# A change to a kernel

A Trainium2 kernel in raw Bass. Each change is traced through the code before it is run; then its result is given, and at the end why.

## The inputs

From the reference program:

~~~python
D_MODEL = 1024
BATCH = 1
SEQ = 512
DEPTH = 1
GRID_W = 64
CTX_LEN = 256
EPS = 1e-6
NA_HEADS = 8
HEAD_DIM = 64
NA_WIDTH = NA_HEADS * HEAD_DIM
NA_ROWS = 8
NA_COLS = 16
ROPE_THETA = 10000.0
SSD_HEADS = 8
SSD_HEAD_DIM = 64
SSD_WIDTH = SSD_HEADS * SSD_HEAD_DIM
SSD_GROUPS = 2
SSD_STATE = 128
SSD_CONV = 3
SSD_CHUNK = 128
GN = SSD_GROUPS * SSD_STATE
XBC_WIDTH = SSD_WIDTH + 2 * GN
MIX_WIDTH = NA_WIDTH + SSD_WIDTH
IN_WIDTH = 3 * NA_WIDTH + SSD_WIDTH + XBC_WIDTH + 2 * SSD_HEADS
D_FF = 2816
FFN_CONV = 3
DEPTH_2 = 2
N_META = 16
ATT_BLOCK = 128
ATT_HEADS = 16
ATT_HEAD_DIM = 64
DN_HEADS = 8
DN_HEAD_DIM = 128
DN_CONV = 4
DN_CHUNK = 64
FFN_DIM = 2816
N_ATTN_LAYERS = (DEPTH_2 + 1) // 2
N_DN_LAYERS = DEPTH_2 // 2
ATT_HD = ATT_HEADS * ATT_HEAD_DIM
DN_HD = DN_HEADS * DN_HEAD_DIM
ATT_IN = 4 * ATT_HD + ATT_HEADS
DN_IN = 4 * DN_HD + 2 * DN_HEADS
NEG = -1e30
_drawn_inputs = setup_inputs
def setup_inputs(seed=0):
    out = dict(first_inputs(seed))
    for name, value in second_inputs(seed + 1).items():
        if name != "x":
            out[name + "_2"] = value
    return out
def setup_inputs(seed=0):
    import zlib
    import numpy as np
    out = dict(_drawn_inputs(seed))
    spreads = {}
    factors = {'rpb': 3.511, 'ssd_conv_b': 7.49, 'ssd_d': 4.266, 'ffn_conv_b': 8.0}
    for name, (base, spread) in spreads.items():
        noise = np.random.default_rng([zlib.crc32(name.encode()), seed]).standard_normal(out[name].shape)
        drawn = base * np.exp(spread * noise) if base else spread * noise
        out[name] = __import__('jax').numpy.asarray(drawn.astype(out[name].dtype))
    for name, factor in factors.items():
        out[name] = (out[name] * factor).astype(out[name].dtype)
    return out
~~~

## The kernel

This version passes the check below. Parts that the changes do not touch are left out, as marked.

~~~python
from contextlib import ExitStack
import numpy as np
import concourse.bass as bass
from concourse import mybir
F = mybir.dt.float32
R = mybir.dt.float32r
ALU = mybir.AluOpType
ACT = mybir.ActivationFunctionType
AX = mybir.AxisListType
D = 1024
KD = D // 128
S = 512
# ... lines 13 to 22 left out
NRAW = 3
NSPLIT = 2
# ... lines 25 to 50 left out
class Queue:
# ... lines 52 to 59 left out
    def dma(self, out, src, landed, *deps):
# ... lines 61 to 63 left out
    def play(self, eng):
        seen = {}
        def flat(x):
            if x is None:
                return
            if isinstance(x, tuple) and len(x) == 2 and isinstance(x[1], int):
                yield x
                return
            for y in x.values() if isinstance(x, dict) else x:
                yield from flat(y)
# ... lines 74 to 83 left out
        self.t, self.free = t, ()
def program(nc, io, stop=None):
    ctx = ExitStack()
    with ctx:
        nsem = [0]
        def sem():
            nsem[0] += 1
            return ctx.enter_context(nc.semaphore(f"s{nsem[0]}"))
        def landing():
            return [sem(), 0]
        def sbt(stack, name, shape, dt=F):
            return stack.enter_context(nc.sbuf_tensor("t_" + name, shape, dt))
        PE, AC, DV, PO, SP = (Queue(sem()) for _ in range(5))
        def now():
            return [(q.sem, q.n) for q in (PE, AC, DV, PO)]
        banks = [Bank(ctx.enter_context(nc.psum_tensor(f"ps{i}", [128, 512], F))) for i in range(8)]
        ring = [0]
        def take():
            for _ in range(8):
                b = banks[ring[0] % 8]
                ring[0] += 1
                if b.free is not None:
                    break
            assert b.free is not None, "every bank still has to be read"
            wait, b.free = b.free, None
            return b, wait
        def mm(out, lhsT, rhs, start, stop_, *deps, sig=False):
            return PE(lambda e: e.matmul(out, lhsT, rhs, start=start, stop=stop_), *deps, sig=sig)
        def tr(out, src, ident, *deps, sig=False):
            return PE(lambda e: e.transpose(out, src, ident), *deps, sig=sig)
        def act(out, src, fn, *deps, **kw):
            return AC(lambda e: e.activation(out, src, fn, **kw), *deps)
        def tt(q, out, a, b, op, *deps):
            return q(lambda e: e.tensor_tensor(out, a, b, op), *deps)
        def ts(q, out, a, s1, s2, op0, op1, *deps):
            if s2 is None:
                return q(lambda e: e.tensor_scalar(out, a, s1, None, op0), *deps)
            return q(lambda e: e.tensor_scalar(out, a, s1, s2, op0, op1), *deps)
# ... lines 122 to 127 left out
        def recip(out, src, *deps):
            return DV(lambda e: e.reciprocal(out, src), *deps)
        def negmax(out, src, *deps):
            return DV(lambda e: e.tensor_reduce(out, src, AX.X, ALU.max, negate=True), *deps)
        def running(out, one, src, *deps):
            return DV(lambda e: e.tensor_tensor_scan(out, one, src, 0.0, MUL, ADD), *deps)
        MUL, ADD, SUB = ALU.mult, ALU.add, ALU.subtract
        xT = sbt(ctx, "xT", [128, KD, L])
        cst = sbt(ctx, "cst", [128, NCST])
        vec = sbt(ctx, "vec", [128, NCOL])
        mod = sbt(ctx, "mod", [128, 48, 2])
# ... lines 139 to 144 stand in the diff
        rstd = sbt(ctx, "rstd", [128, S + CT + 4])
        sqb = [sbt(ctx, f"sqb{i}", [128, S + CT + 4]) for i in range(2)]
        def C(name, p=128, w=128):
            return cst[0:p, CSTAT[name]:CSTAT[name] + w]
        def col(name, i=0, n=1):
            a = COL[name][0] + i
            return vec[:, a:a + n]
        cst_in = SP.dma(cst[:, :], io["cst"], landing())
        vec_in = SP.dma(vec[:, :], io["vec"], landing())
# ... lines 154 to 161 stand in the diff
            for g0, gn in GROUPS:
# ... lines 163 to 170 stand in the diff
        cols_of(io["attn_in"], [D * j + 128 * p for p in range(8) for j in range(4)])
        cols_of(io["attn_out"], chunks(0, D))
        ffn_of(io["up2a"], io["down2a"])
        cols_of(io["dn_in"], [4112 - 128])
        for g in range(2):
            cols_of(io["dn_in"], [D * j + 512 * g + 128 * e for e in range(4) for j in range(3)])
        cols_of(io["dn_in"], chunks(3 * D, D))
        for k0 in (0, 4):
            cols_of(io["dn_out"], chunks(0, D), k0, 4)
        ffn_of(io["up2b"], io["down2b"])
        raw_landed = [landing() for _ in range(NRAW)]
        raw_free = [None] * NRAW
# ... lines 183 to 189 stand in the diff
            while at["dma"] <= min(i, len(panels) - 1):
                j = at["dma"]
                s = j % NRAW
                _, w, k0, kc, c0 = panels[j]
# ... lines 194 to 213 stand in the diff
        def flush(before=len(panels)):
            while later and later[0][0] < before:
                later.pop(0)[1]()
        behind = []
        def tick():
            for _ in range(len(behind)):
                g = behind.pop(0)
                went = next(g, None)
                if went is not None:
                    behind.append(g)
                if went:
                    return
        def drain():
            while behind:
                tick()
        def of(ready, k):
            return ready[k] if isinstance(ready, dict) else ready
        def gemm(n_chunks, kc, act_h, act_l, spans, consume, ready, keep=1, every=0):
# ... lines 232 to 248 stand in the diff
        sq_free = [None, None]
        nsq = [0]
        class Squares:
            def __init__(self, n, chunks):
                step = L // 2 if n == L else 512
                self.n, self.chunks, self.c = n, chunks, 0
                self.spans = [(t, min(step, n - t)) for t in range(0, n, step)]
                self.banks = [take() for _ in self.spans]
            def square(self, a, *deps):
                i = nsq[0] % 2
# ... lines 259 to 261 left out
            def add(self, i, q):
                for (b, wait), (t0, tn) in zip(self.banks, self.spans):
                    self.tok = mm(b.t[:, 0:tn], C("ones"), sqb[i][:, t0:t0 + tn], self.c == 0,
                                  self.c == self.chunks - 1, q, wait if self.c == 0 else None, sig=True)
# ... lines 266 to 274 left out
        def rstd_of(src, n, deps, scale, dst):
            sums = Squares(n, len(src))
            for c, a in enumerate(src):
                sums.square(a, of(deps, c))()
            return sums.root(scale, dst, [of(deps, c) for c in range(len(src))], now())
        def halves(h, l, src, bias, *deps, q=None):
            q = q or DV
            if bias is None:
                a = act(h, src, ACT.Copy, *deps)
                return [a, tt(q, l, src, h.bitcast(F), SUB, a, *deps)]
            a = act(h, src, ACT.Identity, *deps, bias=bias, scale=1.0)
            return [a, stt(DV, l, src, bias, h.bitcast(F), ADD, SUB, a, *deps)]
        def normed_chunk(c, a, n, gain, shift, h, l, rs, *deps):
# ... lines 288 to 291 left out
            sq_free[i] = halves(h, l, t, shift, x, *deps, q=PO if c % 2 else DV)
            return sq_free[i]
        def normed(src, n, gain, shift, h, l, deps, r, after):
            return {c: normed_chunk(c, a, n, gain(c), shift(c) if shift else None, h(c), l(c), rstd[:, 0:n], r,
                                    of(deps, c), after) for c, a in enumerate(src)}
        def last16(name, hh_, hl_, spans, tiles, ready, stack, deps):
# ... lines 298 to 300 left out
            def keep_last(m, bs, tok):
                for b, (t0, tn) in zip(bs, spans):
                    b.free = act(x[96:128, t0:t0 + tn], b.t[96:128, 0:tn], ACT.Copy, tok, deps)
                    done.append(b.free)
            gemm(1, KD, hh_, hl_, lambda m: spans, keep_last, ready)
            b, wait = take()
            at_id = CSTAT["ident"] + 96
            for i, t0 in enumerate(tiles):
# ... lines 309 to 311 left out
        def softplus(out, x, tmp, *deps):
            a, b, c = tmp
            t = ts(DV, a, x, -1.0, None, MUL, None, *deps)
            t = tt(DV, a, a, x, ALU.min, t, *deps)
            t = act(b, a, ACT.Exp, t)
            t = ts(DV, a, b, 1.0, None, ADD, None, t)
            t2 = act(c, a, ACT.Ln, t)
            t = ts(DV, a, a, -1.0, None, ADD, None, t, t2)
            t3 = ts(DV, out, a, 0.0, None, ALU.is_equal, None, t, *deps)
            t = tt(DV, a, a, out, ADD, t3)
            t = recip(a, a, t)
            t4 = tt(DV, c, c, out, ADD, t2, t3)
            t = tt(DV, a, a, c, MUL, t, t4)
            t = tt(DV, a, a, b, MUL, t)
            t5 = ts(DV, c, x, 0.0, None, ALU.max, None, t, *deps)
            return tt(DV, out, a, c, ADD, t, t5)
        def to_features(dst, src, rows, deps, n=512):
            toks = []
            for c0 in range(0, KD, 4):
                b, wait = take()
                for j in range(4):
                    t = tr(b.t[:, j * rows:(j + 1) * rows], src[0:rows, (c0 + j) * 128:(c0 + j + 1) * 128],
                           C("ident", rows, rows), wait, deps, sig=(j == 3))
                view = b.t[:, 0:4 * rows].rearrange("p (j n) -> p j n", j=4)
                b.free = act(dst(c0), view, ACT.Copy, t)
# ... lines 337 to 339 left out
        s1 = ExitStack()
# ... lines 341 to 355 left out
        cs = small[:, 0:16].rearrange("p (c j) -> p c j", j=2)
        comes = [(io["x"][0, 128 * i:128 * i + 128, :], 128, xT, NM + 128 * i) for i in range(4)]
        comes += [(io["ctx"][0, 128 * i:128 * i + 128, :], 128, ctxT, 128 * i) for i in range(2)]
        comes.append((io["meta"], NM, xT, 0))
        come_in = [SP.dma(xin[i][0:n, :], src, landing()) for i, (src, n, _, _) in enumerate(comes)]
# ... lines 361 to 363 left out
        def bring(i, src, *deps):
            ada_in[ADA[i]] = SP.dma(src.rearrange("p (k n) -> p k n", k=KD), panel_of(io["ada_w"], 0, KD, 128 * ADA[i]),
# ... lines 366 to 369 left out
        for i, (_, n, dst, t0) in enumerate(comes):
            toks = to_features(lambda c: dst[:, c:c + 4, t0:t0 + n], xin[i], n, [come_in[i], cst_in])
            x_ready.extend(toks)
            bring(7 + i, xin[i], toks)
        t = act(cs[:, :, 0], col("c", 0, 8), ACT.Silu, vec_in)
        cs_ready = act(cs[:, :, 1], col("c_ctx", 0, 8), ACT.Silu, vec_in)
        def modulation(m, w, wtok):
            b, wait = take()
            for k in range(KD):
                t = mm(b.t[:, 0:2], w[:, k, :], cs[:, k, :], k == 0, k == KD - 1, wtok, cs_ready, wait,
                       sig=(k == KD - 1))
            b.free = ts(DV, mod[:, m, :], b.t[:, 0:2], col("ada_b", m), None, ADD, None, t, vec_in)
            mod_tok[m] = b.free
            return t
        mod_tok = {}
# ... lines 385 to 393 left out
        for i, m in enumerate(ADA):
            read = modulation(m, slots[i % 14].rearrange("p (k n) -> p k n", k=KD), ada_in[m])
            if i < 2:
                bring(14 + i, slots[i], read)
            if m < SC1:
                c = m
                g = ts(DV, gain1[:, 0:2, c], mod[:, SC1 + c, :], 1.0, col("norm1_w", c), ADD, MUL, mod_tok[SC1 + c])
                h_x[c] = normed_chunk(c, xl[c], S, gain1[:, 0, c:c + 1], mod[:, c, 0:1], hh[:, c, 0:S], hl[:, c, 0:S],
                                      rs_x, r, g, mod_tok[c])
                h_c[c] = normed_chunk(c + 1, ctxT[:, c, :], CT, gain1[:, 1, c:c + 1], mod[:, c, 1:2],
                                      hh[:, c, S:S + CT], hl[:, c, S:S + CT], rs_c, r, g, mod_tok[c])
# ... lines 405 to 417 stand in the diff
        cosr, sinr = xbc[:, 0, 0:S], xbc[:, 1, 0:S]
        qs = [xbc[:, 2 + i, 0:S] for i in range(2)]
        rt = [xbc[:, 4 + i, 0:S] for i in range(2)]
        cos_in = SP.dma(cosr, io["rope"][0], landing(), mod_a)
        sin_in = SP.dma(sinr, io["rope"][1], landing(), mod_a)
        both = [(0, S), (S, CT)]
        qs_free, rt_free = [None, None], [None, None]
        qk_ready, v_tok = [], []
        nq = [0]
        def permuted(dst):
# ... lines 428 to 430 left out
        def roped(dst, b, tok):
            i = nq[0] % 2
            nq[0] += 1
            a = act(qs[i], b.t[:, :], ACT.Copy, tok, qs_free[i], after_s0)
            b.free = a
            def rest():
                b2, wait = take()
                t = mm(b2.t[:, :], C("rope"), qs[i], True, True, a, wait, cst_in, sig=True)
# ... lines 439 to 441 left out
                t3 = tt(DV, permuted(dst), natural(qs[i]), natural(rt[i]), ADD, t1, t2)
                qs_free[i] = rt_free[i] = t3
                qk_ready.append(t3)
            put_off(rest)
        def take_q(m, bs, tok):
            roped(qT[:, m, :], bs[0], tok)
        def take_k(m, bs, tok):
            roped(kT[:, m, 0:S], bs[0], tok)
            bs[1].free = act(kT[:, m, S:S + CT], bs[1].t[:, 0:CT], ACT.Copy, tok, after_s0)
            qk_ready.append(bs[1].free)
        def take_v(m, bs, tok):
            bs[0].free = act(permuted(vT[:, m, 0:S]), natural(bs[0].t[:, :]), ACT.Copy, tok, after_s0)
            bs[1].free = act(vT[:, m, S:S + CT], bs[1].t[:, 0:CT], ACT.Copy, tok, after_s0)
            v_tok.extend([bs[0].free, bs[1].free])
# ... lines 456 to 458 left out
        flush()
# ... lines 460 to 464 left out
        t = tt(DV, sp_t[3][:, :].rearrange("p (c h) -> p c h", h=16),
               bv, col("dt_bias", 0, 16).unsqueeze(1).broadcast_to([128, 6, 16]), ADD, tok, after_v)
        b.free = t
# ... lines 468 to 474 left out
        for i, t0 in enumerate(V_AT):
            b, wait = take()
            for m in range(4):
                t = tr(b.t[:, 128 * m:128 * m + 128], vT[:, m, t0:t0 + 128], C("ident"), wait, v_tok, sig=(m == 3))
            b.free = act(V[:, i, :], b.t[:, :], ACT.Copy, t, dt_done)
# ... lines 480 to 482 left out
        NSC = 3
        sco = [sbt(sc, f"sco{i}", [128, 512]) for i in range(NSC)]
# ... lines 485 to 489 left out
        mask_in = SP.dma(mask[:, :, :], io["namask"].rearrange("p (j n) -> p j n", j=4), landing(), dt_done)
# ... lines 491 to 495 left out
        sco_free, pts_free = [dt_done] * NSC, [V_ready, V_ready]
        st = {}
        def na_rel(h):
            rel_free[0] = SP.dma(rel, io["rpb"][h], rel_landed, rel_free[0])
        na_rel(0)
        na_done = []
        def na_scores(i):
# ... lines 503 to 505 left out
            bias_tok[j] = tt(PO, bias[:, j, :], rel[:, x0:x0 + 256], mask[:, j, :], ADD, rel_free[0], mask_in,
# ... lines 507 to 512 left out
            mm(b.t[:, 0:256], q, kT[p0:p0 + 64, h // 2, 8 * KS[j]:8 * KS[j] + 256], True, True, wait, qk_ready)
            t = mm(b.t[:, 256:512], q, kT[p0:p0 + 64, h // 2, S:S + CT], True, True, sig=True)
            s = sco[i % NSC]
            t1 = stt(DV, s[:, 0:256], b.t[:, 0:256], 0.125, bias[:, j, :], MUL, ADD, t, bias_tok[j],
                     sco_free[i % NSC])
            t2 = ts(DV, s[:, 256:512], b.t[:, 256:512], 0.125, None, MUL, None, t, sco_free[i % NSC])
# ... lines 519 to 523 left out
        def na_turn(i):
            s = sco[i % NSC]
            t5 = recip(rs[:, i:i + 1], rs[:, i:i + 1], st[i])
            b, wait = take()
            for k in range(4):
                t = tr(b.t[:, 128 * k:128 * k + 128], s[:, 128 * k:128 * k + 128], C("ident"), wait, st[i],
                       sig=(k == 3))
            sco_free[i % NSC] = t
            b.free = act(pts[i % 2], b.t[:, :], ACT.Copy, t, pts_free[i % 2])
            st[i] = (t5, b.free)
        def na_values(i):
            h, j = divmod(i, 4)
            b, wait = take()
            for k, v in enumerate((*VI[j], 7, 8)):
                t = mm(b.t[:, 0:64], pts[i % 2][:, 128 * k:128 * k + 128], V[:, v, 64 * h:64 * h + 64], k == 0, k == 3,
                       wait, st[i][1], V_ready, sig=(k == 3))
            pts_free[i % 2] = t
            b.free = ts(DV, otm[:, j, 64 * h:64 * h + 64], b.t[:, 0:64], rs[:, i:i + 1], None, MUL, None, t, st[i][0],
                        V_ready)
            na_done.append(b.free)
        def na_all():
            for i in range(32 + 3):
                if i < 32:
                    na_scores(i)
                    yield 1
                if i >= 3:
                    na_values(i - 3)
                    yield 1
                if 2 <= i < 34:
                    na_turn(i - 2)
                    yield 1
# ... lines 555 to 558 left out
        def take_xbc(m, bs, tok):
            i = m % 2
            u = pad[i]
            t1 = act(u[:, 1:1 + S], bs[0].t[:, :], ACT.Copy, tok, pad_free[i], zero_tok)
            t2 = act(u[:, S + 2:S + 2 + CT], bs[1].t[:, 0:CT], ACT.Copy, tok, pad_free[i], zero_tok)
            bs[0].free, bs[1].free = t1, t2
            y = xbc[:, m, :]
            t = ts(DV, y, u[:, 0:NW], col("conv_w0", m), col("conv_b", m), MUL, ADD, t1, t2, after_v)
            t = stt(DV, y, u[:, 1:1 + NW], col("conv_w1", m), y, MUL, ADD, t)
            t = stt(DV, y, u[:, 2:2 + NW], col("conv_w2", m), y, MUL, ADD, t)
            pad_free[i] = t
            if m % 4 == 3:
                y = xbc[:, m - 3:m + 1, :]
                xbc_tok.append(act(y, y, ACT.Silu, t))
        def take_z(m, bs, tok):
            bs[0].free = act(zs[:, m, :], bs[0].t[:, :], ACT.Copy, tok, after_s0)
            if m == 3:
                zs_tok.append(act(zs[:, :, :], zs[:, :, :], ACT.Silu, bs[0].free))
# ... lines 577 to 582 stand in the diff
        sa.close()
        behind.append(rest_of_mod())
        sa = ExitStack()
        hh = sbt(sa, "mh", [128, KD, S], R)
        hl = sbt(sa, "ml", [128, KD, S], R)
        mix_ready = {}
        for j in range(4):
            b, wait = take()
            for m in range(4):
                t = tr(b.t[:, 128 * m:128 * m + 128], otm[:, j, 128 * m:128 * m + 128], C("ident"), wait, na_done,
                       sig=(m == 3))
# ... lines 594 to 596 left out
            high = [act(hv[m], src[m], ACT.Copy, t, na_end) for m in range(4)]
            low = [tt(DV, lv[m], src[m], hv[m].bitcast(F), SUB, high) for m in range(4)]
            b.free = low
            for m in range(4):
                mix_ready.setdefault(m, []).extend([high[m], low[m]])
# ... lines 602 to 619 left out
        t = act(small[:, 16:32], col("a_log", 0, 16), ACT.Exp, vec_in, na_end)
        t = stt(DV, dA[:, :, :], dts[:, :, :], -1.0,
                small[:, 16:32].unsqueeze(1).broadcast_to([128, 6, 16]), MUL, MUL, t, dt_tok, na_end)
        dA_tok = t
        b, wait = take()
        bv = b.t[:, 0:96].rearrange("p (c h) -> p c h", h=16)
        mm(bv[:, :, 0:8], C("upper"), dA[:, :, 0:8], True, True, t, wait)
        t = mm(bv[:, :, 8:16], C("lower"), dA[:, :, 8:16], True, True, sig=True)
        cum_tok = copy(DV, cumc[:, :, :], bv, t, na_end)
        b.free = cum_tok
        b2, wait = take()
        bv2 = b2.t[:, 0:96].rearrange("p (c h) -> p c h", h=16)
        t = mm(bv2, C("ones"), dA[:, :, :], True, True, wait, dA_tok, sig=True)
        t1 = tt(DV, wend[:, :, :], bv2, cumc[:, :, :], SUB, t, cum_tok, na_end)
        cd = act(cdec[:, :, :], bv2, ACT.Exp, t, t1, na_end)
        b2.free = cd
# ... lines 636 to 638 left out
        for c in range(6):
            b, wait = take()
            b2, wait2 = take()
            for m in range(4):
                t = tr(b.t[:, 128 * m:128 * m + 128], xbc[:, m, TOK[c]:TOK[c] + 128], C("ident"), wait, xbc_tok[0],
                       sig=(m == 3))
            b.free = act(xtm[:, c, :], b.t[:, :], ACT.Copy, t, na_end)
            for m in range(2):
                t = tr(b2.t[:, 128 * m:128 * m + 128], xbc[:, 4 + m, TOK[c]:TOK[c] + 128], C("ident"), wait2, xbc_tok,
                       sig=(m == 1))
            b2.free = act(Btm[:, c, :], b2.t[:, 0:256], ACT.Copy, t, na_end)
# ... lines 650 to 656 left out
        def over(x, n):
            return x.unsqueeze(2).broadcast_to([128, x.shape[1], n])
        def state(d, c, first):
            i = nx[0] % 2
            nx[0] += 1
            t = tt(PO if d else DV, heads(xw[i][:, :]), heads(xtm[:, c, :]), over(wend[:, c, 8 * d:8 * d + 8], 64), MUL,
                   xt_tok[c], wend_tok, xw_free[i])
            b, wait = take()
            for g in range(2):
                t2 = mm(b.t[:, 256 * g:256 * g + 256], Btm[:, c, 128 * g:128 * g + 128],
# ... lines 667 to 774 left out
        def add_gated(g, sums):
            def consume(m, bs, tok):
                bs[0].free = stt(DV, xl[m], bs[0].t[:, :], mod[:, g + m, 0:1], xl[m], MUL, ADD, tok, mod_b, x_tok[m])
                x_tok[m] = bs[0].free
                if sums:
                    put_off(sums.square(xl[m], x_tok[m]))
# ... lines 781 to 783 left out
        flush()
# ... lines 785 to 791 left out
        f_ready = normed(xl, S, lambda c: gain1[:, 2, c:c + 1], lambda c: mod[:, SH2 + c, 0:1],
# ... lines 793 to 798 left out
        gz = [fill(PO, gp[i][:, :], 0.0, out_done) for i in range(2)]
# ... lines 800 to 803 left out
        def take_up1(m, bs, tok):
            f = cur[0] + m // 2
            i = (m // 2) % 2
            if m % 2 == 0:
                t = act(gp[i][:, 1:1 + S], bs[0].t[:, :], ACT.Copy, tok, gp_free[i], gz)
                bs[0].free = t
                y, u = gy[i][:, :], gp[i]
                t = ts(DV, y, u[:, 0:S], col("fconv_w0", f), col("fconv_b", f), MUL, ADD, t, gy_free[i], out_done)
                t = stt(DV, y, u[:, 1:1 + S], col("fconv_w1", f), y, MUL, ADD, t)
                t = stt(DV, y, u[:, 2:2 + S], col("fconv_w2", f), y, MUL, ADD, t)
# ... lines 814 to 826 left out
        flush()
        r = sums.root(1.0 / D, rstd)
        x_tok = {c: stt(DV, xl[c], xl[c], col("final_norm_w", c), rstd[:, 0:S], MUL, MUL, r) for c in range(KD)}
# ... lines 830 to 837 left out
        def forgetting(hh, hl, h_ready, oh, ol, begin):
# ... lines 839 to 846 left out
            t = tt(DV, x3, bv, col("b_forget", 0, 16).unsqueeze(1).broadcast_to([128, 5, 16]), ADD, tok, begin)
            b.free = t
            t = ts(DV, sp_t[3][:, :], sp_t[3][:, :], -1.0, None, MUL, None, t)
            t = softplus(lf[:, :, :].rearrange("p c h -> p (c h)"), sp_t[3][:, :],
                         [x[:, :] for x in sp_t[:3]], t, begin)
            def gates():
                b, wait = take()
                b2, wait2 = take()
                for n, (t0, tn) in enumerate(TILES):
                    o = b2.t[0:16, 0:NM] if n == 0 else b.t[0:16, 128 * (n - 1):128 * n]
                    t2 = tr(o, lf[0:tn, n, :], C("ident", tn, tn), t, wait, wait2, sig=True)
                b2.free = act(cT[:, 0:NM], b2.t[0:16, 0:NM], ACT.Copy, t2, begin)
                b.free = act(cT[:, NM:L], b.t[0:16, 0:512], ACT.Copy, t2, begin)
                t3 = fill(DV, one[:, :], 1.0, begin)
                return running(cT[:, :], one[:, :], cT[:, :], t3, b.free, b2.free)
            c_tok = gates()
            sc.close()
            aq, ak, aog = ([sbt(sb_, f"{x}{i}", [128, L]) for i in range(2)] for x in ("aq", "ak", "aog"))
# ... lines 865 to 871 stand in the diff
            otm = [sbt(sb_, f"aot{i}", [128, 5, 128]) for i in range(2)]
            rs = sbt(sb_, "ars", [128, 80])
            mx = sbt(sb_, "amx", [128, 80])
            start = [begin, c_tok]
            pair_free = [start, start]
            tq_free, tv_free = [start, start], [start]
            ready, q_cp = {}, {}
            def take_pair(p):
                s = p % 2
                def consume(m, bs, tok):
                    if m < 2:
                        sq = []
                        for (ap, t0, tn), b in zip(pair_view(bs), bs):
                            a1 = act((aq, ak)[m][s][:, t0:t0 + tn], ap, ACT.Copy, tok, pair_free[s])
# ... lines 886 to 888 left out
                        if m == 1:
                            put_off(norms)
                    elif m == 2:
                        cp = []
                        for (ap, t0, tn), b in zip(pair_view(bs), bs):
                            b.free = act(tv[:, t0:t0 + tn], ap, ACT.Copy, tok, tv_free[0])
                            cp.append(b.free)
                        put_off(lambda: values(cp))
                    else:
# ... lines 898 to 901 left out
                        ready[p, "og"] = toks
                def norms():
                    done = [[], []]
                    sums = []
                    for j in range(2):
                        for t0, tn in HALF:
                            b, wait = take()
                            t = mm(b.t[:, 0:tn], C("block64"), tq[j][:, t0:t0 + tn], True, True, wait, q_cp[j],
# ... lines 910 to 916 left out
                    for j, dst in enumerate((aq[s], ak[s])):
                        t = recip(tq[j][:, :], tq[j][:, :], done[j])
                        tq_free[j] = stt(DV, dst[:, :], dst[:, :], col(("q_norm", "k_norm")[j]), tq[j][:, :], MUL,
                                         MUL, t, q_cp[j])
                        toks.append(tq_free[j])
                    ready[p, "qk"] = toks
                def values(cp):
                    b, wait = take()
                    b2, wait2 = take()
                    for n, (t0, tn) in enumerate(TILES):
                        o = b2.t[0:tn, 0:128] if n == 0 else b.t[:, 128 * (n - 1):128 * n]
                        t = tr(o, tv[:, t0:t0 + tn], C("ident"), wait, wait2, cp, sig=True)
                    tv_free[0] = t
                    b2.free = act(V[s][0:NM, 0, :], b2.t[0:NM, 0:128], ACT.Copy, t, pair_free[s])
                    b.free = act(V[s][:, 1:5, :], b.t[:, :].rearrange("p (n f) -> p n f", n=4), ACT.Copy, t,
                                 pair_free[s])
                    ready[p, "v"] = [b.free, b2.free]
                return consume
            negc_tok, negc_free = {}, [start, start]
            sco_free, pts_free, otm_free = [start] * NSC, [start] * NPT, [start] * 2
            st, o_parts, mixed = {}, {}, {}
            def gate_of(h):
                toks = []
                for t0, tn in HALF:
                    b, wait = take()
                    t = mm(b.t[:, 0:tn], C("ident", 16, 128)[:, h:h + 1].to_broadcast([16, 128]),
                           cT[:, t0:t0 + tn], True, True, c_tok, wait, sig=True)
                    b.free = act(negc[h % 2][:, t0:t0 + tn], b.t[:, 0:tn], ACT.Copy, t, negc_free[h % 2])
                    toks.append(b.free)
                negc_tok[h] = toks
            def scores(i):
                h, n = divmod(i, 5)
                if n == 3 and h < 15:
                    gate_of(h + 1)
                p, p0 = h // 2, 64 * (h % 2)
                t0, tn = TILES[n]
                nk = t0 + tn
                s = sco[i % NSC]
                cuts = [(0, nk)] if nk <= 512 else [(0, 272), (272, nk - 272)]
                t1 = []
                for a, w in cuts:
                    b, wait = take()
                    t = mm(b.t[0:tn, 0:w], aq[p % 2][p0:p0 + 64, t0:t0 + tn], ak[p % 2][p0:p0 + 64, a:a + w],
                           True, True, wait, ready[p, "qk"], sig=True)
                    b.free = stt(DV, s[0:tn, a:a + w], b.t[0:tn, 0:w], 0.125, negc[h % 2][0:tn, a:a + w],
                                 MUL, ADD, t, negc_tok[h], sco_free[i % NSC])
                    t1.append(b.free)
                if n == 4:
                    negc_free[h % 2] = t1
                t2 = tt(DV, s[0:tn, t0:nk], s[0:tn, t0:nk], C("causal", tn, tn), ADD, t1)
                t3 = negmax(mx[0:tn, i:i + 1], s[0:tn, 0:nk], t1, t2, start)
                st[i] = act(s[0:tn, 0:nk], s[0:tn, 0:nk], ACT.Exp, t3, bias=mx[0:tn, i:i + 1],
                            accum_out=rs[0:tn, i:i + 1])
            def turn(i):
                h, n = divmod(i, 5)
                qn = TILES[n][1]
                s, p = sco[i % NSC], pts[i % NPT]
                t5 = recip(rs[0:qn, i:i + 1], rs[0:qn, i:i + 1], st[i])
                toks = [t5]
                b2, wait2 = take()
                t = tr(b2.t[0:NM, 0:qn], s[0:qn, 0:NM], C("ident", qn, qn), wait2, st[i], sig=True)
                if n:
                    b, wait = take()
                    for k in range(1, n + 1):
                        t = tr(b.t[:, 128 * (k - 1):128 * k], s[0:qn, TILES[k][0]:TILES[k][0] + 128],
                               C("ident"), wait, sig=(k == n))
                    b.free = act(p[:, 128:128 + 128 * n], b.t[:, 0:128 * n], ACT.Copy, t, pts_free[i % NPT])
                    toks.append(b.free)
                sco_free[i % NSC] = t
                b2.free = act(p[0:NM, 0:qn], b2.t[0:NM, 0:qn], ACT.Copy, t, pts_free[i % NPT])
                st[i] = [toks, b2.free]
            def weigh(i):
                h, n = divmod(i, 5)
                qn = TILES[n][1]
                p = pts[i % NPT]
                pr, f0 = h // 2, 64 * (h % 2)
                b, wait = take()
                for k in range(n + 1):
                    kn = TILES[k][1]
                    t = mm(b.t[0:qn, 0:64], p[0:kn, 128 * k:128 * k + qn], V[pr % 2][0:kn, k, f0:f0 + 64],
                           k == 0, k == n, wait, st[i], ready[pr, "v"], sig=(k == n))
                pts_free[i % NPT] = t
                b.free = ts(DV, otm[pr % 2][0:qn, n, f0:f0 + 64], b.t[0:qn, 0:64], rs[0:qn, i:i + 1], None, MUL, None,
                            t, st[i], otm_free[pr % 2])
                o_parts.setdefault(pr, []).append(b.free)
            def gated(pr):
                o, g = otm[pr % 2], aog[pr % 2]
                b, wait = take()
                b2, wait2 = take()
                t = tr(b2.t[:, 0:NM], o[0:NM, 0, :], C("ident", NM, NM), wait, wait2, o_parts[pr])
                for n in range(1, 5):
                    t = tr(b.t[:, 128 * (n - 1):128 * n], o[:, n, :], C("ident"), sig=(n == 4))
                otm_free[pr % 2] = t
                t1 = tt(DV, g[:, 0:NM], g[:, 0:NM], b2.t[:, 0:NM], MUL, t, ready[pr, "og"])
                t2 = tt(DV, g[:, NM:L], g[:, NM:L], b.t[:, :], MUL, t, ready[pr, "og"])
                b2.free, b.free = t1, t2
# ... lines 1013 to 1033 stand in the diff
                    tick()
                gemm(4, KD, hh, hl, both, take_pair(p), h_ready, every=2 if p else 0)
                flush()
                if p == 0:
                    gate_of(0)
            drain()
            sb_.close()
            return mixed
        def deltanet(kT, vT, acc, r):
            begin = now()
            sb_ = ExitStack()
# ... lines 1045 to 1049 left out
            lev_in = SP.dma(lev[:, :], io["lev"], landing(), begin)
# ... lines 1051 to 1059 left out
            h_ready = normed(xa, L, lambda c: col("mix_pre1", c), None, lambda c: hh[:, c, :],
# ... lines 1061 to 1066 left out
            t = tt(DV, x3, bv[:, :, 8:16], col("dn_dt_bias", 0, 8).unsqueeze(1).broadcast_to([128, 5, 8]),
                   ADD, tok, beta_tok, begin)
# ... lines 1069 to 1071 left out
            t2 = act(small[:, 32:40], col("dn_a_log", 0, 8), ACT.Exp, vec_in)
            gl_tok = stt(DV, gl[:, :, :], gl[:, :, :], -1.0,
                         small[:, 32:40].unsqueeze(1).broadcast_to([128, 5, 8]), MUL, MUL, t, t2)
# ... lines 1075 to 1078 left out
            mm(b.t[0:NM, 0:8], C("upper", NM, NM), gl[0:NM, 0, :], True, True, gl_tok, wait, wait2)
            mm(b.t[:, 8:40], C("upper"), gl[:, 1:5, :], True, True)
            mm(b2.t[:, 0:8], C("ones", NM, 128), gl[0:NM, 0, :], True, True)
            t = mm(b2.t[:, 8:40], C("ones"), gl[:, 1:5, :], True, True, sig=True)
# ... lines 1083 to 1087 left out
            t3 = tt(DV, gend, v58(b2.t[:, 0:40]), gcum, SUB, t1, t2)
# ... lines 1089 to 1094 left out
            zt = [fill(PO, pad[i][:, 0:3], 0.0, list(h_ready.values())) for i in range(2)]
# ... lines 1096 to 1099 left out
            def take_qkv(g):
                def consume(m, bs, tok):
# ... lines 1102 to 1108 left out
                    for (ap, t0, tn), b in zip(pair_view(bs), bs):
                        b.free = act(u[:, 3 + t0:3 + t0 + tn], ap, ACT.Copy, tok, pad_free[i], zt)
                        cp.append(b.free)
                    t = ts(DV, y, u[:, 0:L], col("dnc0", w), None, MUL, None, cp, begin)
                    for x in range(1, 4):
                        t = stt(DV, y, u[:, x:x + L], col(f"dnc{x}", w), y, MUL, ADD, t)
# ... lines 1115 to 1117 left out
                    act3 = [act(d[:, h, :], d[:, h, :], ACT.Silu, conv_tok[x]) for x, d in enumerate((qT, kT, vT))]
                    sq = [act(cq[x][:, 0:L], d[:, h, :], ACT.Square, act3[x], cq_free[x])
                          for x, d in enumerate((qT, kT))]
                    put_off(lambda: norms(h, act3, sq))
                return consume
            def norms(h, act3, sq):
                sums = []
                for x in range(2):
                    for t0, tn in HALF:
                        b, wait = take()
                        t = mm(b.t[:, 0:tn], C("ones"), cq[x][:, t0:t0 + tn], True, True, wait, sq[x], sig=True)
# ... lines 1129 to 1150 left out
            def unit(G, n, s):
# ... lines 1152 to 1180 left out
                for e, h in enumerate(hs):
                    t = mm(P4(b)[:, e, :], kT[:, h, sl], kT[:, h, sl], True, True, wait, qkv, sig=(e == 3))
                for e, h in enumerate(hs):
                    tq = mm(P4(b2)[:, e, :], kT[:, h, sl], qT[:, h, sl], True, True, wait2, sig=(e == 3))
# ... lines 1185 to 1194 left out
                for e, h in enumerate(hs):
                    t = tr(KT4(b)[:, e, :], kT[:, h, sl], C("ident"), wait, sig=(e == 3))
                for e, h in enumerate(hs):
                    tv = tr(KT4(b2)[:, e, :], vT[:, h, sl], C("ident"), wait2, sig=(e == 3))
# ... lines 1199 to 1206 left out
                for e in range(4):
                    ty = tr(P4(b)[:, e, :], B("As")[:, e, :], C("ident", tn, tn), a1, wait, sig=(e == 3))
# ... lines 1209 to 1212 left out
                for x in lv[1:]:
# ... lines 1214 to 1221 left out
                    for e in range(4):
                        ty = mm(halves4(b)[:, e], B("As")[:, e, :], cut(B("T"), e, 0), True, True, a1, T_t, wait,
# ... lines 1224 to 1230 left out
                    if not last:
                        b, wait = take()
                        for e in range(4):
                            z1 = mm(halves4(b)[:, e], B("TT")[:, e, :], cut(B("Y"), e, 0), True, True, yt, TT_t, wait,
                                    sig=(e == 3))
                    b2, wait2 = take()
                    for e in range(4):
                        z2 = mm(halves4(b2)[:, e], B("Y")[:, e, :], cut(B("TT"), e, 1), True, True, yt, TT_t, wait2,
# ... lines 1239 to 1250 left out
                if n:
                    b, wait = take()
                    for e, h in enumerate(hs):
                        t = mm(KT4(b)[:, e, :], kT[:, h, sl], Sd[G][:, 128 * e:128 * e + 128], True, True, wait,
# ... lines 1255 to 1260 left out
                for e in range(4):
                    t = mm(KT4(b)[:, e, :], B("TT")[:, e, :], full("Rr")[:, e, :], True, True, TT_t, rv, wait,
# ... lines 1263 to 1271 left out
                for e, h in enumerate(hs):
                    t = mm(F4(b)[:, e, :], full("T")[:, e, :], B("QK")[:, e, :], True, n == 0, u_t, qk, wait,
# ... lines 1274 to 1308 left out
            def finish(G):
                while nstate[G] < 5:
                    tick()
                for e0 in (4 * G, 4 * G + 2):
                    sums = []
                    for m in (e0, e0 + 1):
                        s = Squares(L, 1)
                        s.square(qT[:, m, :], o_tok[G])()
                        sums.append(s)
                    for j, m in enumerate((e0, e0 + 1)):
                        r = sums[j].root(1.0 / 128, cq[j], cq_free[j])
                        y = qT[:, m, :]
                        cq_free[j] = stt(DV, y, y, col("dn_o_norm"), cq[j][:, 0:L], MUL, MUL, r)
                        t = tt(DV, y, y, ogT[:, m, :], MUL, cq_free[j], og_tok[G])
                        mixed[m] = halves(oh[:, m, :], ol[:, m, :], y, None, t, h_read, q=PO if j else DV)
# ... lines 1324 to 1477 left out
def constants():
# ... lines 1479 to 1483 left out
    ones = np.ones((128, 128), f32)
# ... lines 1485 to 1503 left out
    for j, ks in enumerate([0, 8, 24, 32]):
# ... lines 1505 to 1510 left out
def layout(inputs):
# ... lines 1512 to 1516 left out
    parts = {
# ... lines 1518 to 1554 left out
def kernel(**inputs):
# ... lines 1556 to 1558 left out
    arrays, io = {}, {}
    for name, a in layout(inputs).items():
        arrays[f"in_{name}"] = a
        io[name] = nc.dram_tensor(f"in_{name}", a.shape, mybir.dt.from_np(a.dtype), kind="ExternalInput").ap()
    io["out"] = nc.dram_tensor("out_0", (1, S, D), F, kind="ExternalOutput").ap()
# ... lines 1564 to 1566 left out
~~~

## The check

Each version is built for the chip and then run in the instruction-level simulator with its race detector on. The run must end, and the outputs must be finite and agree with the reference within bounds. A version can fail by a data race, a semaphore race, a deadlock, NaN or inf, wrong values, a read of memory that it has not written, or a refusal by the build. The simulator fills memory that was never written with NaN and refuses most reads of bytes that still belong to an earlier tile.

## Change 1, to the kernel above

~~~diff
--- before.py
+++ after.py
@@ -139,6 +139,8 @@
         gain1 = sbt(ctx, "gain1", [128, 3, KD])
         small = sbt(ctx, "small", [128, 48])
         eps = sbt(ctx, "eps", [128, 1])
+        part = [sbt(ctx, f"part{i}", [128, 128]) for i in range(2)]
+        part_free = [None, None]
         raw = [sbt(ctx, f"raw{i}", [128, KD, 128]) for i in range(NRAW)]
         wh = [sbt(ctx, f"wh{i}", [128, KD, 128], R) for i in range(NSPLIT)]
         wl = [sbt(ctx, f"wl{i}", [128, KD, 128], R) for i in range(NSPLIT)]
@@ -154,8 +156,8 @@
         eps_in = fill(DV, eps[:, :], EPS)
         SETUP = [cst_in, vec_in, eps_in]
         panels = []
-        def cols_of(w, starts, k0=0, kc=KD, parts=True):
-            panels.extend((parts, w, k0, kc, c) for c in starts)
+        def cols_of(w, starts, k0=0, kc=KD, kind="split"):
+            panels.extend((kind, w, k0, kc, c) for c in starts)
         def chunks(c0, n):
             return range(c0, c0 + n, 128)
         def ffn_of(w_up, w_down):
@@ -163,8 +165,10 @@
                 cols_of(w_up, [c for m in range(g0, g0 + gn) for c in (128 * m, FF + 128 * m)])
                 cols_of(w_down, chunks(0, D), g0, gn)
         cols_of(io["w_in"], [*chunks(0, 1536), 3088 - 128])
-        cols_of(io["w_in"], [*chunks(2048, 1024), *chunks(1536, 512)])
-        cols_of(io["ada_w"], chunks(2048, 4096), parts=False)
+        for i, c in enumerate([*chunks(2048, 1024), *chunks(1536, 512)]):
+            cols_of(io["w_in"], [c])
+            cols_of(io["ada_w"], [2048 + 128 * i], kind="mod")
+        cols_of(io["ada_w"], chunks(2048 + 128 * 12, 4096 - 128 * 12), kind="paced")
         cols_of(io["w_out"], chunks(0, D))
         ffn_of(io["up1"], io["down1"])
         cols_of(io["attn_in"], [4112 - 128])
@@ -183,7 +187,7 @@
         raw_in = {}
         split_free = [None] * NSPLIT
         split_at = {}
-        at = {"dma": 0, "split": 0, "use": 0, "nsplit": 0}
+        at = {"dma": 0, "split": 0, "use": 0, "nsplit": 0, "nmod": 0}
         def panel_of(w, k0, kc, c0):
             return w[k0 * 128:(k0 + kc) * 128, c0:c0 + 128].rearrange("(k p) n -> p k n", p=128)
         def load(i):
@@ -194,20 +198,45 @@
                 raw_in[j] = SP.dma(raw[s][:, 0:kc, :], panel_of(w, k0, kc, c0), raw_landed[s], raw_free[s])
                 raw_free[s] = None
                 at["dma"] += 1
+        def split_next():
+            j = at["split"]
+            load(j)
+            s, r = at["nsplit"] % NSPLIT, j % NRAW
+            kc = panels[j][3]
+            high = act(wh[s][:, 0:kc, :], raw[r][:, 0:kc, :], ACT.Copy, raw_in[j], split_free[s])
+            low = tt(DV, wl[s][:, 0:kc, :], raw[r][:, 0:kc, :], wh[s][:, 0:kc, :].bitcast(F), SUB,
+                     high, raw_in[j], split_free[s])
+            raw_free[r] = low
+            split_at[at["nsplit"]] = (s, [high, low])
+            at["nsplit"] += 1
+            at["split"] += 1
+            load(j + NRAW)
+        def modulate_next():
+            j = at["split"]
+            load(j)
+            at["split"] += 1
+            r = j % NRAW
+            x = raw[r]
+            t = tt(PO, x[:, :, :], x[:, :, :], cs[:, :, 0].unsqueeze(2).broadcast_to([128, KD, 128]), MUL, raw_in[j],
+                   cs_ready)
+            t = tt(PO, x[:, 0:4, :], x[:, 0:4, :], x[:, 4:8, :], ADD, t)
+            t = tt(PO, x[:, 0:2, :], x[:, 0:2, :], x[:, 2:4, :], ADD, t)
+            m = 16 + at["nmod"]
+            i = m % 2
+            t = raw_free[r] = tt(PO, part[i][:, :], x[:, 0, :], x[:, 1, :], ADD, t, part_free[i])
+            at["nmod"] += 1
+            load(j + NRAW)
+            def finish():
+                b, wait = take()
+                p = part_free[i] = mm(b.t[:, 0:1], part[i][:, :], C("ones", 128, 1), True, True, t, wait, sig=True)
+                b.free = mod_tok[m] = ts(DV, mod[:, m, 0:1], b.t[:, 0:1], col("ada_b", m), None, ADD, None, p, vec_in)
+            return finish
         def split(i):
-            while at["split"] <= min(i, len(panels) - 1) and panels[at["split"]][0]:
-                j = at["split"]
-                load(j)
-                s, r = at["nsplit"] % NSPLIT, j % NRAW
-                kc = panels[j][3]
-                high = act(wh[s][:, 0:kc, :], raw[r][:, 0:kc, :], ACT.Copy, raw_in[j], split_free[s])
-                low = tt(DV, wl[s][:, 0:kc, :], raw[r][:, 0:kc, :], wh[s][:, 0:kc, :].bitcast(F), SUB,
-                         high, raw_in[j], split_free[s])
-                raw_free[r] = low
-                split_at[j] = (s, [high, low])
-                at["nsplit"] += 1
-                at["split"] += 1
-                load(j + NRAW)
+            while at["nsplit"] <= i and at["split"] < len(panels) and panels[at["split"]][0] != "paced":
+                if panels[at["split"]][0] == "mod":
+                    put_off(modulate_next())
+                else:
+                    split_next()
         later = []
         def put_off(step):
             later.append((at["use"], step))
@@ -232,17 +261,21 @@
             for m in range(n_chunks):
                 i = at["use"]
                 split(i + 1)
-                s, wtok = split_at[i]
+                s, (high, low) = split_at[i]
                 sp = spans(m)
                 bs = [take() for _ in sp]
-                todo = [(k, w, a) for k in range(kc) for w, a in ((wh, act_h), (wh, act_l), (wl, act_h))]
-                for n, (k, w, a) in enumerate(todo):
+                todo = []
+                for ks in (range(kc // 2), range(kc // 2, kc)):
+                    todo += [(k, wh, a, high) for k in ks for a in (act_h, act_l)]
+                    todo += [(k, wl, act_h, low) for k in ks]
+                for n, (k, w, a, wtok) in enumerate(todo):
                     for (b, wait), (t0, tn) in zip(bs, sp):
                         last = mm(b.t[:, 0:tn], w[s][:, k, :], a[:, k, t0:t0 + tn], n == 0, n == len(todo) - 1,
                                   wait if n == 0 else None, wtok, of(ready, k), sig=(n == len(todo) - 1))
                     if every and n % every == every - 1 and n < len(todo) - 1:
                         tick()
                 split_free[s] = last
+                split(i + 2)
                 flush(i - keep)
                 consume(m, [b for b, _ in bs], last)
                 at["use"] += 1
@@ -405,13 +438,10 @@
         load(NRAW - 1)
         mod_a = list(mod_tok.values())
         def rest_of_mod():
-            for m in range(16, 48):
-                i = at["use"]
-                load(i)
-                raw_free[i % NRAW] = modulation(m, raw[i % NRAW], raw_in[i])
-                at["use"] += 1
-                at["split"] = at["use"]
-                load(i + NRAW)
+            while panels[at["split"]][0] == "paced":
+                finish = modulate_next()
+                yield 1
+                finish()
                 yield 1
         h_ready = {c: [h_x[c], h_c[c]] for c in range(KD)}
         after_s0 = now()
@@ -577,6 +607,7 @@
         behind.append(na_all())
         gemm(8, KD, hh, hl, lambda m: both, take_xbc, h_ready, every=2)
         gemm(4, KD, hh, hl, lambda m: both[:1], take_z, h_ready, every=2)
+        flush()
         drain()
         na_end = now()
         sc.close()
@@ -865,7 +896,7 @@
             V = [sbt(sb_, f"av{i}", [128, 5, 128]) for i in range(2)]
             tq = [sbt(sb_, f"atq{i}", [128, L]) for i in range(2)]
             tv = sbt(sb_, "atv", [128, L])
-            NSC, NPT = 4, 3
+            NSC, NPT = 5, 3
             negc = [sbt(sb_, f"anc{i}", [128, L]) for i in range(2)]
             sco = [sbt(sb_, f"asc{i}", [128, L]) for i in range(NSC)]
             pts = [sbt(sb_, f"apt{i}", [128, 640]) for i in range(NPT)]
@@ -1013,21 +1044,35 @@
                 mixed[pr] = halves(oh[:, pr, :], ol[:, pr, :], g[:, :], None, t1, t2, begin, q=PO)
                 pair_free[pr % 2] = [t, mixed[pr]]
             def attend():
-                for i in range(80 + 6):
-                    if i < 80:
-                        while (i // 10, "v") not in ready:
-                            yield 0
-                        scores(i)
+                ns = nt = nw = ng = 0
+                while ng < 8:
+                    go = ns < 80 and (ns // 10, "v") in ready
+                    went = 0
+                    if go and ns - nt < NSC - 1:
+                        scores(ns)
+                        ns += 1
+                        if ns % 5 == 1:
+                            scores(ns)
+                            ns += 1
+                        went = 1
                         yield 1
-                    if 5 <= i < 85:
-                        weigh(i - 5)
+                    if nw == 10 * (ng + 1):
+                        gated(ng)
+                        ng += 1
+                        went = 1
                         yield 1
-                    if 3 <= i < 83:
-                        turn(i - 3)
+                    if nw < nt and (nt - nw > 1 or not go):
+                        weigh(nw)
+                        nw += 1
+                        went = 1
                         yield 1
-                    if i > 5 and (i - 6) % 10 == 9:
-                        gated((i - 6) // 10)
+                    if nt < ns and (ns - nt > 2 or not go) and nt - nw < NPT:
+                        turn(nt)
+                        nt += 1
+                        went = 1
                         yield 1
+                    if not went:
+                        yield 0
             behind.append(attend())
             for p in range(8):
                 while p > 1 and p - 2 not in mixed:
~~~

### Trace

1. The hunks in order.
- New SBUF tiles `part[0..1]` [128,128] and `part_free`; 1 KiB per partition together.
- `cols_of` takes `kind`; the panel list becomes 13 "split", then 12 pairs (split, mod), then 20 "paced", then `w_out`.
- `at["nmod"]` is added.
- `split` is divided into `split_next` and `modulate_next`; `split_at` is now keyed by `nsplit`. GpSimd writes `raw` in place and then `part[i]`; a deferred `finish` takes a bank and reads `part[i]` on TensorE.
- `gemm` reorders its matmuls, waits on `high` and `low` separately, and calls `split(i + 2)` after `split_free[s] = last`.
- `rest_of_mod` walks the "paced" panels.
- A `flush()` is added before `drain()`.
- The attention's `NSC` goes from 4 to 5.
- `attend` becomes a counter-driven loop.

2. Panel numbering. Panels 0..12 are splits 0..12. Panel 13 is split 13, panel 14 is mod 0 (m=16), panel 15 is split 14, panel 16 is mod 1, up to panel 36 = mod 11 (m=27). Paced panels are 37..56, m=28..47. The total is 12+20 = 32 modulation chunks, matching the old `range(16, 48)`. Weight starts: 2048+128·k for mod k, and m=16+k gives column 128·m = 2048+128·k. This closes.

3. Split slots. Does `split(i + 2)` overwrite weights still in use? In gemm i, split i+2 goes to slot i%2 and waits for `split_free[i%2] = last`, set one line earlier. Split i+1 was recorded in gemm i-1 after that gemm's `last`. `split_at[i]` with `i = at["use"]` agrees, because `rest_of_mod` no longer advances `use` and mod panels do not advance `nsplit`. Closed by `split_free[s] = last` preceding the call.

4. Matmul order. `todo` covers each k in two halves with high×act_h, high×act_l and low×act_h, 24 terms for kc=8. `n == 0` starts and `n == len(todo) - 1` stops. The first low matmul waits on `low`. For any kc, the two ranges cover 0..kc-1; a kc of 1 would leave the first range empty and the second whole. This closes.

5. Raw slots. Panel j uses `j % 3`. For a mod panel the last reader is the final GpSimd add, stored by `t = raw_free[r] = tt(PO, part...)`, and `load(j + NRAW)` follows it. The in-place product waits for `raw_in[j]` and `cs_ready`. Each following add waits for the previous `t`; operands stay on the same partitions. All are SBUF fp32, so GpSimd's exclusion from PSUM is respected. `cs[:, :, 0]` is written by the Silu on ScalarE before `cs_ready`'s instruction on the same queue, which the Trainium skill's PSUM page calls strict FIFO; the later Exp writes columns 16:32 of `small` and leaves it intact. This closes.

6. The deferred read. `finish` performs `mm(b.t[:, 0:1], part[i][:, :], C("ones", 128, 1), ..., t, wait)`. The sum over partitions of the eight-k sum is correct in value, if `part[i]` still holds that chunk. When is `part_free[i]` set? Only inside `finish`. When does `finish` get recorded relative to the next `modulate_next` with the same parity?

7. By hand. In gemm i, entering `split(i + 2)`, `nsplit` is i+2. For i from 12 to 23 the next panel is mod i-12, so `put_off(modulate_next())` runs with tag `at["use"]` = i; up to gemm 22, split i+2 is then recorded. Immediately afterwards `flush(i - keep)` with `keep=1` pops entries with tag < i-1.
- gemm 12: mod 0, part[0], tag 12. flush(11) pops none of these.
- gemm 13: mod 1, part[1], tag 13. flush(12): tag 12 < 12 is false, so mod 0 stays.
- gemm 14: mod 2, m=18, part[0], tag 14, recorded with the old `part_free[0]` = None. Only then flush(13) runs mod 0's `finish`.
- gemm 15: mod 3, m=19, part[1], recorded with `part_free[1]` still None; then flush(14) runs mod 1's `finish`.
- gemm 16: mod 4, part[0]. `part_free[0]` is now mod 0's matmul, not mod 2's. flush(15) then runs mod 2's `finish`.
The last of the run, gemm 23, records mod 11 with `part_free[1]` one user behind in the same way.

8. Could an unseen flush break this up? A flush might sit between gemm 12 and 13, which would clear mod 0. Gemms 13..20 are one call, `gemm(8, KD, hh, hl, lambda m: both, take_xbc, h_ready, every=2)`, with default `keep`. Inside it, `take_xbc` flushes nothing. The ticks run `na_all`, whose printed body holds no flush; a few lines of `na_scores` are left out. So the mod 3 / mod 1 pair in gemm 15 stands on the printed lines.

9. Is the pair ordered by another route? Mod 3's GpSimd write to `part[1]` waits for its own `t`, preceded by `raw_in[20]` and `cs_ready`. Panel 20's load waits for slot 2, last freed by `low` of panel 17 (split 15). That split waits for `split_free[1]`, the last matmul of gemm 13. Mod 1's matmul is issued on PE after gemm 15's matmuls, hence later than that point. So nothing makes the write follow the read. In the other direction the matmul waits only for mod 1's own `t`, an earlier GpSimd count, and for its bank. Queue order on PE gives no order against GpSimd; the Trainium skill's architecture page says engines are parallel and synchronise only through semaphores. The write and the read of `part[1]` are unordered. The later write may well land first, since behind GpSimd's earlier work it needs a DMA and four adds while PE has gemm 15 to get through; then chunk 17 would receive chunk 19's sums.

10. Semaphores of this path. `landing()` stays one per raw slot, and each load is behind the slot's last reader, so no increments of different DMAs overlap on one semaphore. No semaphore fault is added.

11. Banks. `finish` takes one bank and sets `b.free` in the same call, so no bank is held. Its zero region is the bank it alone owns. This closes.

12. Paced part. `finish()` runs after one yield and before the next `modulate_next`, so `part_free` is current; the new `flush()` before `drain()` settles mods 10 and 11 before m=28. Here the ordering is sound, in contrast to step 7. The loop ends at panel 57, which is "split".

13. `attend`. `ns - nt < 4` permits one score, or two when `ns % 5 == 1`, so at most 5 are live in five `sco` slots. `turn` needs `nt - nw < 3` with three `pts`, and `weigh` needs `nw < nt`. At `ns=5, nt=0`, turn proceeds; with `not go` everything drains. `gated(ng)` is tested before the next `weigh`, so pair 0's output is read before pair 2's is written. At the end ns=nt=nw=80 gives ng=8. No hang.

14. Space. The growth is 1 KiB plus one `asc` tile of about 2 KiB; the whole total cannot be formed from the printed lines.

15. Weighing. The split renumbering, matmul order, paced walk and attention loop hold. The deferred `finish` runs one flush too late for two `part` buffers: mod 3's GpSimd write to `part[1]` carries no wait on mod 1's TensorE read. That missing edge exists on every schedule; wrong modulation values are its possible consequence. The forecast is a data race reported on `part` during the xbc gemm.

Verdict before the run: it fails with a data race (chance of passing: 4 in 100).

### Result

The version failed with a data race.

~~~text
RaceCondition: Single-core race (core 0)
READ(t_part0) without proper synchronization with prior op WRITE(t_part0) which is Pool instruction #26, but this READ is only synchronized with Pool instructions through #21.
Prior Instruction I-28273 :  PL TensorTensor wait:S[s4]>=20 out=[dt.float32@t_part0_set:[[128, 128], [1, 128]]] in=[dt.float32@t_raw0_set:[[1024, 128], [1, 128]], dt.float32@t_raw0_set+128:[[1024, 128], [1, 128]]] op=AluOpType.add  update:S[s4]++1
Current Instruction I-1943 :  PE Matmult wait:S[s3]>=149 out=[dt.float32@ps6_set:[[512, 128], [1, 1]]] in=[dt.float32@t_cst_set+384:[[896, 128], [1, 1]], dt.float32@t_part0_set:[[128, 128], [1, 128]]] start_tensor_calc=True stop_tensor_calc=True tile_size=(128, 128) tile_position=(0, 0)  update:S[s1]++1
~~~

## Trying a fix

Step 7 found it. The message's Pool write takes `t_raw0`: panel 18, mod 2, recorded in gemm 14. The PE read of `t_part0` is mod 0's `finish`, which `flush(13)` records only afterwards. Flushing before `split(i + 2)` gives every even and odd pair its `part_free` edge.

~~~diff
--- before.py
+++ after.py
@@ -276,6 +276,6 @@
                         tick()
                 split_free[s] = last
+                flush(i - keep)
                 split(i + 2)
-                flush(i - keep)
                 consume(m, [b for b, _ in bs], last)
                 at["use"] += 1
~~~

In gemm 14, `flush(13)` now records mod 0's `finish` before mod 2 takes `part_free[0]`; gemm 15 does the same for mods 1 and 3, and so on to mod 11. `split_free` is still set before the split. No tile or bank is added. The remaining risk is a second fault hidden so far, in the attention loop or the left-out users of `mod`. Chance of passing: 86 in 100.

The patched version passed the check.

The run confirms that the swapped order removes the report and that no second fault appears; the patched version was not run on a chip. The patch cures the fault: with the `finish` two chunks back already recorded, `part_free[i]` is a real wait. GpSimd's last add, and so the reload of that raw slot, now waits for a TensorE read queued behind the current gemm, and the deferred steps are queued ahead of the next split. A third `part` buffer with `m % 3` is another place to mend (not run).

## Why change 1 failed

The rule comes from the code and the message: a buffer rewritten by another engine must wait for its last reader, so that reader must be recorded before the next writer picks up the buffer's free token, unless another wait already puts the write after that read. Before the change no such gap existed: `raw_free[i % NRAW] = modulation(...)` recorded the TensorE reads and stored their token before the next load. A chip could be harmed: the Trainium skill says engines synchronise only through semaphores, so chunk 16 may get chunk 18's sums (not run).

The trace in hindsight. The forecast was right. Step 7 decided it. The trace then followed mod 1 and mod 3 on `part[1]`; the message names the other buffer, one gemm earlier, with the same defect. Step 8's doubt, a flush between gemm 12 and gemm 13, bears on the reported pair: lines between them are left out, and it is the message that shows mod 0 still deferred when mod 2 was recorded.

Step 9 is false in "a DMA and four adds": the code has one multiply and three adds. Step 12 is false in "settles mods 10 and 11": gemm 24's `flush(23)` already runs mod 10 (tag 22), so only mod 11 is left. The patched version showed no fault in the attention loop or the matmul order.

To carry over. When a change defers the reader of a small rotating buffer, count how many new writes are recorded before the deferred read sets the buffer's free token, and either require more buffers than that or record the deferred read first, unless another wait already puts the new write after that read.
